# A change to a kernel

A Trainium2 kernel in Tile. Each change is traced through the code before it is run; then its result is given, and at the end why.

## The inputs

From the reference program:

~~~python
D_MODEL = 2048
BATCH = 1
SEQ = 256
DEPTH = 2
MIX_WIDTH = D_MODEL
N_MLSTM_HEADS = 4
MLSTM_HEAD_DIM = MIX_WIDTH // 2 // N_MLSTM_HEADS
MLSTM_WIDTH = N_MLSTM_HEADS * MLSTM_HEAD_DIM
N_RET_HEADS = 4
RET_HEAD_DIM = MIX_WIDTH // 2 // N_RET_HEADS
RET_WIDTH = N_RET_HEADS * RET_HEAD_DIM
CONV_WIDTH = 4
GATE_SOFTCAP = 15.0
CHUNK = 128
ROPE_BASE = 10000.0
EVEN_IN_WIDTH = 4 * MLSTM_WIDTH + 2 * N_MLSTM_HEADS + 4 * RET_WIDTH
N_ATTN_HEADS = 16
ATTN_HEAD_DIM = MIX_WIDTH // N_ATTN_HEADS
N_IDX_HEADS = 16
IDX_HEAD_DIM = 64
MAX_TOPK = 256
Q_BLOCK = 128
ODD_IN_WIDTH = (N_ATTN_HEADS * ATTN_HEAD_DIM + 2 * ATTN_HEAD_DIM
                + N_IDX_HEADS * IDX_HEAD_DIM + IDX_HEAD_DIM + N_IDX_HEADS)
REL_BUCKETS = 32
REL_MAX_DISTANCE = 128
D_FF = 4 * D_MODEL
N_EVEN = (DEPTH + 1) // 2
N_ODD = DEPTH // 2
EPS = 1e-6
kernel_name = "hybrid_mlstm_retention_dsa_trunk"
_drawn_inputs = setup_inputs
def setup_inputs(seed: int = 0) -> dict:
    key = jax.random.key(seed)
    ks = jax.random.split(key, 20)
    f32 = jnp.float32
    nrm = lambda k, shp: jax.random.normal(k, shp, f32)
    gate_b = jnp.concatenate([
        0.1 * nrm(ks[10], (N_EVEN, N_MLSTM_HEADS)),
        jnp.linspace(3.0, 6.0, N_MLSTM_HEADS, dtype=f32)[None, :] + 0.1 * nrm(ks[11], (N_EVEN, N_MLSTM_HEADS)),
    ], axis=-1)
    return {
        "x": nrm(ks[0], (BATCH, SEQ, D_MODEL)),
        "c": nrm(ks[1], (BATCH, D_MODEL)),
        "ada_w": nrm(ks[2], (DEPTH, D_MODEL, 6 * D_MODEL)) * D_MODEL ** -0.5,
        "ada_b": 0.01 * nrm(ks[3], (DEPTH, 6 * D_MODEL)),
        "norm1_g": 1.0 + 0.02 * nrm(ks[4], (DEPTH, D_MODEL)),
        "norm2_g": 1.0 + 0.02 * nrm(ks[5], (DEPTH, D_MODEL)),
        "mlp_w1": nrm(ks[6], (DEPTH, D_MODEL, D_FF)) * D_MODEL ** -0.5,
        "mlp_w2": nrm(ks[7], (DEPTH, D_FF, D_MODEL)) * D_FF ** -0.5,
        "even_w_in": nrm(ks[8], (N_EVEN, D_MODEL, EVEN_IN_WIDTH)) * D_MODEL ** -0.5,
        "even_conv_w": nrm(ks[9], (N_EVEN, CONV_WIDTH, 2 * MLSTM_WIDTH)) * CONV_WIDTH ** -0.5,
        "even_gate_b": gate_b,
        "even_head_norm_g": 1.0 + 0.02 * nrm(ks[12], (N_EVEN, N_MLSTM_HEADS + N_RET_HEADS, MLSTM_HEAD_DIM)),
        "even_w_out": nrm(ks[13], (N_EVEN, MIX_WIDTH, D_MODEL)) * MIX_WIDTH ** -0.5,
        "odd_w_in": nrm(ks[14], (N_ODD, D_MODEL, ODD_IN_WIDTH)) * D_MODEL ** -0.5,
        "odd_q_norm_g": 1.0 + 0.02 * nrm(ks[15], (N_ODD, ATTN_HEAD_DIM)),
        "odd_k_norm_g": 1.0 + 0.02 * nrm(ks[16], (N_ODD, ATTN_HEAD_DIM)),
        "odd_w_out": nrm(ks[17], (N_ODD, MIX_WIDTH, D_MODEL)) * MIX_WIDTH ** -0.5,
        "rel_bias": 0.5 * nrm(ks[18], (REL_BUCKETS, N_ATTN_HEADS)),
    }
def setup_inputs(seed=0):
    import zlib
    import numpy as np
    out = dict(_drawn_inputs(seed))
    spreads = {}
    factors = {'norm1_g': 3.724,
     'even_head_norm_g': 6.058,
     'odd_q_norm_g': 8.0,
     'odd_k_norm_g': 8.0,
     'rel_bias': 4.139}
    for name, (base, spread) in spreads.items():
        noise = np.random.default_rng([zlib.crc32(name.encode()), seed]).standard_normal(out[name].shape)
        drawn = base * np.exp(spread * noise) if base else spread * noise
        out[name] = __import__('jax').numpy.asarray(drawn.astype(out[name].dtype))
    for name, factor in factors.items():
        out[name] = (out[name] * factor).astype(out[name].dtype)
    return out
~~~

## The kernel

This version passes the check below. Parts that the changes do not touch are left out, as marked.

~~~python
import math
from contextlib import ExitStack
import numpy as np
import concourse.bass as bass
import concourse.tile as tile
from concourse import mybir
from concourse._compat import with_exitstack
F32 = mybir.dt.float32
F32R = mybir.dt.float32r
I32 = mybir.dt.int32
AF = mybir.ActivationFunctionType
OP = mybir.AluOpType
AX = mybir.AxisListType
PSUM = bass.MemoryType.PSUM
DRAM = bass.MemoryType.DRAM
P = 128
T = 256
D = 2048
KT = D // P
DFF = 8192
EPS = 1e-6
NEG = -3.0e38
TAKEN = -3.4e38
# ... lines 24 to 28 left out
def _cuts(d):
    out, o = {}, 0
    for n, w in d.items():
        out[n] = (o, w)
        o += w
    return out, o
# ... lines 35 to 68 left out
def bcast(ap, n):
    a = [list(s) for s in ap.ap]
    return bass.AP(tensor=ap.tensor, offset=ap.offset, ap=[a[0], [0, n]] + a[1:])
def back(ap):
    a = [list(s) for s in ap.ap]
    return bass.AP(tensor=ap.tensor, offset=ap.offset + a[1][1] - 1, ap=[a[0], [-1, a[1][1]]])
@with_exitstack
def tile_trunk(ctx: ExitStack, tc: tile.TileContext, io, out):
    nc = tc.nc
    V, S, G, PE, SP = nc.vector, nc.scalar, nc.gpsimd, nc.tensor, nc.sync
    keep = ctx.enter_context(tc.tile_pool(name="keep", bufs=1))
    hsp = ctx.enter_context(tc.tile_pool(name="hsp", bufs=18))
    wp = ctx.enter_context(tc.tile_pool(name="wp", bufs=3))
    tmp = ctx.enter_context(tc.tile_pool(name="tmp", bufs=3))
    small = ctx.enter_context(tc.tile_pool(name="small", bufs=4))
    lin = ctx.enter_context(tc.tile_pool(name="lin", bufs=4, space=PSUM))
    mix = ctx.enter_context(tc.tile_pool(name="mix", bufs=1, space=PSUM))
    dram = ctx.enter_context(tc.tile_pool(name="dram", bufs=1, space=DRAM))
    free = [0, 1, 2, 3]
    def bank(which=None):
        if which is None:
            which = free.pop(0)
            free.append(which)
        return mix.tile([P, 512], F32, tag=f"M{which}", name=f"M{which}")
    def lbank():
        return lin.tile([P, 512], F32, tag="L", name="L")
    def sums(n):
        return [lbank() if i < 4 else bank(i - 4) for i in range(n)]
    def mm(o, a, b, start=True, stop=True):
        PE.matmul(o, a, b, start=start, stop=stop, skip_group_check=True)
    c0o, c0w = _cuts(_C0)
    c0 = keep.tile([P, c0w], F32, name="c0")
    SP.dma_start(c0, io["c0"])
    ident, ones = c0[:, 0:128], c0[:, 128:256]
    one1 = c0[:, 128:129]
    epsc = keep.tile([P, 1], F32, name="epsc")
    V.memset(epsc, EPS)
    adab = io["ada_b"].rearrange("l (r p) -> l r p", p=P)
    prm = keep.tile([P, 384], F32, name="prm")
    x = io["x"][0]
    xT = keep.tile([P, KT, T], F32, name="xT")
    mod = [keep.tile([P, 96], F32, name=f"mod{l}") for l in range(2)]
    acol = keep.tile([P, 2, 2, KT], F32, name="acol")
    cond = keep.tile([P, KT], F32, name="cond")
    rows_of = [
        [(adab[0], 96), (io["c"][0].rearrange("(r p) -> r p", p=P), 16),
         (io["even_head_norm_g"][0].rearrange("h (r p) -> (h r) p", p=P), 16)],
        [(adab[1], 96), (io["norm1_g"][0].rearrange("(r p) -> r p", p=P), 16),
         (io["norm2_g"][0].rearrange("(r p) -> r p", p=P), 16)],
        [(io["norm1_g"][1].rearrange("(r p) -> r p", p=P), 16),
         (io["norm2_g"][1].rearrange("(r p) -> r p", p=P), 16),
         (io["even_conv_w"][0].rearrange("j (r p) -> (j r) p", p=P), 64),
         (io["odd_q_norm_g"], 1), (io["odd_k_norm_g"], 1)],
    ]
    def load_rows(i):
        r = tmp.tile([P, P], F32, tag="rows", bufs=3, name="rows")
        o = 0
        for ap, n in rows_of[i]:
            SP.dma_start(r[o:o + n, :], ap)
            o += n
        return r, o
    def put_rows(i, r, n):
        b = bank()
        PE.transpose(b[:, 0:n], r[0:n, :], ident[0:n, 0:n])
        V.tensor_copy(prm[:, i * 128:i * 128 + n], b[:, 0:n])
    bada = [prm[:, 0:96], prm[:, 128:224]]
# ... lines 135 to 139 left out
    def newton(y, v, a):
        V.tensor_tensor(a, y, y, op=OP.mult)
        V.scalar_tensor_tensor(a, a, -0.5, v, op0=OP.mult, op1=OP.mult)
        V.scalar_tensor_tensor(y, a, 1.5, y, op0=OP.add, op1=OP.mult)
    def rsqrt(y, v, n):
        a = small.tile([P, 16], F32, tag="rs_a", name="rs_a")[:, :n]
        V.tensor_scalar(y.bitcast(I32), v.bitcast(I32), 1, None, op0=OP.logical_shift_right)
        V.tensor_scalar(y.bitcast(I32), y.bitcast(I32), -1, 0x5F3759DF, op0=OP.mult, op1=OP.add)
        for _ in range(3):
            newton(y, v, a)
    def st(n, tag):
        return small.tile([P, 16], F32, tag=tag, name=tag)[:, :n]
    def spread(cols, which=None):
        dg = tmp.tile([P, T], F32, tag="diag", bufs=2, name="diag")
        for t in range(2):
            V.tensor_scalar(dg[:, t * P:(t + 1) * P], ident, cols[:, t:t + 1], None, op0=OP.mult)
        b = bank(which)
        mm(b[:, 0:T], ones, dg)
        return b[:, 0:T]
    def hs_tile():
        return hsp.tile([P, 2 * T], F32R, tag="hs", name="hs")
    def split_to_hs(src):
        h = hs_tile()
        S.copy(h[:, 0:T], src)
        V.tensor_tensor(h[:, T:2 * T], src, h[:, 0:T].bitcast(F32), op=OP.subtract)
        return h
    def wsplit(raw, n):
        wh = wp.tile([P, 1024], F32R, tag="wh", name="wh")
        wl = wp.tile([P, 1024], F32R, tag="wl", name="wl")
        with tc.high_priority(offset=60):
            S.copy(wh[:, :n], raw[:, :n])
            V.tensor_tensor(wl[:, :n], raw[:, :n], wh[:, :n].bitcast(F32), op=OP.subtract)
        return wh, wl
    def wload(W, k0, kper, cols):
        w = sum(c1 - c0_ for c0_, c1 in cols)
        raw = wp.tile([P, 1024], F32, tag="raw", bufs=4, name="raw")
        rv = raw[:, :kper * w].rearrange("p (k c) -> p k c", k=kper)
        o = 0
        for a, b in cols:
            SP.dma_start(rv[:, :, o:o + b - a],
                         W[k0 * P:(k0 + kper) * P, a:b].rearrange("(k p) c -> p k c", p=P))
            o += b - a
        return wsplit(raw, kper * w)
    def tmul(o, h, wh, wl, c, m, start, stop):
        mm(o[0:m, 0:2 * T], wh[:, c:c + m], h[:, 0:2 * T], start=start, stop=False)
        mm(o[0:m, 0:T], wl[:, c:c + m], h[:, 0:T], start=False, stop=stop)
    def linear(W, nk, kper, cols, hget, plan, evac, banks, stag=1, fill=None):
        w = sum(b - a for a, b in cols)
        bs = [None] * len(plan)
        batch = []
        steps = list(range(0, nk, kper))
        for i, k0 in enumerate(steps):
            batch.append((k0, wload(W, k0, kper, cols)))
            if fill is not None:
                fill()
            if len(steps) - 1 - i < stag and i != len(steps) - 1:
                continue
            hh = {k: hget(k) for kb, _ in batch for k in range(kb, kb + kper)}
            for j, tl in enumerate(plan):
                if bs[j] is None:
                    bs[j] = banks(j)
                for q, (c, m) in enumerate(tl):
                    for kb, (wh, wl) in batch:
                        for kk in range(kper):
                            k = kb + kk
                            f = tmul if len(tl) == 1 else nmul2(q)
                            f(bs[j], hh[k], wh, wl, kk * w + c, m, k == 0 and q == 0, k == nk - 1)
                if k == nk - 1:
                    evac(j, bs[j])
            batch = []
    def nmul2(q):
        qs = slice(q * T, (q + 1) * T)
        def f(o, h, wh, wl, c, m, start, stop):
            mm(o[0:m, qs], wh[:, c:c + m], h[:, 0:T], start=start, stop=False)
            mm(o[0:m, qs], wh[:, c:c + m], h[:, T:2 * T], start=False, stop=False)
            mm(o[0:m, qs], wl[:, c:c + m], h[:, 0:T], start=False, stop=stop)
        return f
    PAIRS = [[(0, P), (P, P)], [(2 * P, P), (3 * P, P)]]
    def linear_n(W, nk, kper, c0_, hget, evac, fill=None):
        bs = [lbank() for _ in range(2)]
        for k0 in range(0, nk, kper):
            wh, wl = wload(W, k0, kper, [(c0_, c0_ + 512)])
            if fill is not None:
                fill()
            for t in range(2):
                for kk in range(kper):
                    k = k0 + kk
                    nmul(bs[t], hget(k), t, wh[:, kk * 512:(kk + 1) * 512], wl[:, kk * 512:(kk + 1) * 512],
                         k == 0, k == nk - 1)
        for t in range(2):
            evac(t, bs[t])
    def nmul(o, h, t, wh, wl, start, stop):
        hi = h[:, t * P:(t + 1) * P]
        lo = h[:, T + t * P:T + (t + 1) * P]
        mm(o, hi, wh, start=start, stop=False)
        mm(o, hi, wl, start=False, stop=False)
        mm(o, lo, wh, start=False, stop=stop)
    def put_sum(dst, b, m=P):
        t = tmp.tile([P, T], F32, tag="half", name="half")
        S.copy(t[0:m], b[0:m, T:2 * T])
        V.tensor_tensor(dst, b[0:m, 0:T], t[0:m], op=OP.add)
    def row_sums(dst, tiles, func=AF.Copy, which=None):
        b = bank(which)
        for i, t in enumerate(tiles):
            PE.transpose(b[:, i * P:(i + 1) * P], t, ident)
        for i in range(len(tiles)):
            j = tmp.tile([P, P], F32, tag="junk", bufs=2, name="junk")
            S.activation(j, b[:, i * P:(i + 1) * P], func, accum_out=dst[:, i:i + 1])
    def ada_cols(l, acc, c, hf):
        ks = slice(c * KT + 8 * hf, c * KT + 8 * hf + 8)
        cs = st(8, "adac")
        for q in range(2):
            row_sums(cs[:, 4 * q:4 * q + 4], [acc[:, j * P:(j + 1) * P] for j in range(4 * q, 4 * q + 4)], which=3)
        V.tensor_tensor(mod[l][:, ks], cs, bada[l][:, ks], op=OP.add)
        if c in (1, 4):
            n = c // 3
            V.scalar_tensor_tensor(acol[:, l, n, 8 * hf:8 * hf + 8], mod[l][:, ks], 1.0,
                                   ngain[l, n][:, 8 * hf:8 * hf + 8], op0=OP.add, op1=OP.mult)
    def ada_steps(chunks):
        for l, c in chunks:
            for hf in range(2):
                acc = wp.tile([P, 1024], F32, tag="acc", bufs=2, name="acc")
                for kr in range(KT):
                    r = wp.tile([P, 1024], F32, tag="ada", bufs=2, name="ada")
                    cs = c * D + hf * 1024
                    SP.dma_start(r, io["ada_w"][l, kr * P:(kr + 1) * P, cs:cs + 1024])
                    if kr == 0:
                        V.tensor_scalar(acc, r, cond[:, kr:kr + 1], None, op0=OP.mult)
                    else:
                        V.scalar_tensor_tensor(acc, r, cond[:, kr:kr + 1], acc, op0=OP.mult, op1=OP.add)
                    if kr == KT - 1:
                        ada_cols(l, acc, c, hf)
                    yield
    class Fill:
        def __init__(self, chunks, slots):
            self.g = ada_steps(chunks)
            self.n = 32 * len(chunks)
            self.rate = self.n / max(1, slots - 2)
            self.due = 0.0
            self.done = 0
        def __call__(self):
            self.due += self.rate
            while self.done < min(self.n, int(self.due)):
                next(self.g)
                self.done += 1
        def flush(self):
            for _ in self.g:
                pass
    def shift(l, c):
        return mod[l][:, c * KT:(c + 1) * KT]
    class Norm:
        def __init__(self):
            self.acc = tmp.tile([P, T], F32, tag="ssq", bufs=1, name="ssq")
            self.n = 0
            self.last = []
        def add(self, k):
            s = tmp.tile([P, T], F32, tag="sq", bufs=3, name="sq")
            S.activation(s, xT[:, k, :], AF.Square)
            if self.n == 0:
                V.tensor_copy(self.acc, s)
            elif self.n < KT - 2:
                V.tensor_tensor(self.acc, self.acc, s, op=OP.add)
            else:
                self.last.append(s)
            if self.n == 9:
                w = st(1, "warm")
                S.activation(w, s[:, 0:1], AF.Sqrt)
            self.n += 1
        def finish(self, l, n):
            b = bank()
            mm(b[:, 0:T], ones, self.acc, start=True, stop=False)
            mm(b[:, 0:T], ones, self.last[0], start=False, stop=False)
            mm(b[:, 0:T], ones, self.last[1], start=False, stop=True)
            y = tmp.tile([P, T], F32, tag="nm", bufs=1, name="nm")
            v, a = (tmp.tile([P, T], F32, tag="sq", bufs=3, name="sq") for _ in range(2))
            S.activation(y, b[:, 0:T], AF.Sqrt, scale=1.0 / D, bias=epsc)
            V.tensor_scalar(v, b[:, 0:T], 1.0 / D, EPS, op0=OP.mult, op1=OP.add)
            V.reciprocal(y, y)
            newton(y, v, a)
            rb = y
            sh = shift(l, 3 * n)
            hs = []
            for k in range(KT):
                t = tmp.tile([P, T], F32, tag="half", name="half")
                V.scalar_tensor_tensor(t, xT[:, k, :], acol[:, l, n, k:k + 1], rb, op0=OP.mult, op1=OP.mult)
                h = hs_tile()
                S.activation(h[:, 0:T], t, AF.Identity, bias=sh[:, k:k + 1])
                V.scalar_tensor_tensor(h[:, T:2 * T], t, sh[:, k:k + 1], h[:, 0:T].bitcast(F32),
                                       op0=OP.add, op1=OP.subtract)
                hs.append(h)
            return hs
    def residual(W, nk, hget, gate, norm, groups, stag, fill):
        k0 = 0
        for plan, banks in groups:
            n = sum(len(tl) for tl in plan)
            first = [k0 + sum(len(tl) for tl in plan[:j]) for j in range(len(plan))]
            def evac(j, b, plan=plan, first=first):
                for q in range(2):
                    k = first[j] + (q if len(plan[j]) == 2 else 0)
                    V.scalar_tensor_tensor(xT[:, k, :], b[:, q * T:(q + 1) * T], gate[:, k:k + 1], xT[:, k, :],
                                           op0=OP.mult, op1=OP.add)
                    if norm is not None and (q == 1 or len(plan[j]) == 2):
                        norm.add(k)
            linear(W, nk, 1, [(k0 * P, (k0 + n) * P)], hget, plan, evac, banks, stag=stag, fill=fill)
            k0 += n
    def out_groups():
        plan = [[(2 * j * P, P), ((2 * j + 1) * P, P)] for j in range(4)]
        return [(plan, lambda j: lbank())] * 2
    def mlp_groups():
        plan = [[(6 * P, P), (7 * P, P)]] + [[(j * P, P)] for j in range(6)]
        plan = plan[1:] + plan[:1]
        return [(plan, lambda j: lbank() if j < 4 else bank(j - 4))] * 2
    def mlp(l, hs, fill1, fill2, norm):
        with ExitStack() as es:
            zp = es.enter_context(tc.tile_pool(name=f"z{l}", bufs=1))
            z = [None] * (DFF // P)
            rot_ = [0]
            def banks1(j):
                rot_[0] += 1
                i = rot_[0] % 7
                return lbank() if i < 4 else bank(i - 4)
            free[:] = [3]
            for g in range(DFF // 512):
                def evac(j, b, g=g):
                    a = tmp.tile([P, T], F32, tag="half", name="half")
                    put_sum(a, b)
                    zt = zp.tile([P, T], F32, tag=f"z{4 * g + j}", name="z")
                    V.scalar_tensor_tensor(zt, a, 0.0, a, op0=OP.max, op1=OP.mult)
                    z[4 * g + j] = zt
                linear(io["mlp_w1"][l], KT, 2, [(g * 512, (g + 1) * 512)], lambda k: hs[k],
                       [[(j * P, P)] for j in range(4)], evac, banks1, fill=fill1)
            if fill1 is not None:
                fill1.flush()
            residual(io["mlp_w2"][l], DFF // P, lambda k: split_to_hs(z[k]), shift(l, 5), norm, mlp_groups(), 2,
                     fill2)
            if fill2 is not None:
                fill2.flush()
            free[:] = [0, 1, 2, 3]
    wE = io["even_w_in"][0]
    v_of = {}
    hs = [None] * KT
    mixs = ExitStack()
    vp = mixs.enter_context(tc.tile_pool(name="vp", bufs=3))
    gp = mixs.enter_context(tc.tile_pool(name="gp", bufs=1))
    emat = []
    def vtile():
        v = vp.tile([P, 2, 2, 260], F32, tag="v", name="v")
        G.memset(v[:, :, :, 256:257], 1.0)
        return v
    def put_v(v, t, b):
        S.copy(v[:, t, :, 0:256], b.rearrange("p (h c) -> p h c", h=2))
    with ExitStack() as es:
        sp0 = es.enter_context(tc.tile_pool(name="start", bufs=1))
        r0, n0 = load_rows(0)
        turns = ["wh", "wl"] * 2 + ["raw"] * 4 + ["wh", "wl"]
        def wraw(name="raw"):
            tag = turns.pop(0)
            turns.append(tag)
            return wp.tile([P, 1024], F32, tag=tag, bufs=4 if tag == "raw" else 3, name=name)
        xn = [[wraw("xn") for _ in range(2)] for _ in range(2)]
        for t in range(2):
            for q in range(2):
                SP.dma_start(xn[t][q], x[t * P:(t + 1) * P, q * 1024:(q + 1) * 1024])
        rows = [load_rows(i) for i in (1, 2)]
        put_rows(0, r0, n0)
        S.activation(cond, prm[:, 96:112], AF.Silu)
        for i in (1, 2):
            put_rows(i, *rows[i - 1])
        ss, v, r = st(4, "nv"), st(2, "nw"), st(2, "nr")
        for t in range(2):
            for q in range(2):
                junk = wp.tile([P, 1024], F32, tag="acc", bufs=2, name="junk")
                S.activation(junk, xn[t][q], AF.Square, accum_out=ss[:, 2 * q + t:2 * q + t + 1])
        V.tensor_tensor(v, ss[:, 0:2], ss[:, 2:4], op=OP.add)
        V.tensor_scalar(v, v, 1.0 / D, EPS, op0=OP.mult, op1=OP.add)
        rsqrt(r, v, 2)
        for q in range(2):
            for t in range(2):
                V.tensor_scalar(xn[t][q], xn[t][q], r[:, t:t + 1], None, op0=OP.mult)
            for k in range(0, 8, 2):
                b = bank()
                for i in range(4):
                    PE.transpose(b[:, i * P:(i + 1) * P],
                                 xn[i % 2][q][:, (k + i // 2) * P:(k + i // 2 + 1) * P], ident)
                S.copy(xT[:, 8 * q + k:8 * q + k + 2, :].rearrange("p k t -> p (k t)"), b)
        free[:] = [3]
        def cond_pair(pr):
            acc = sp0.tile([P, 2, T], F32, tag="acc0", bufs=2, name="acc0")
            for kq in range(4):
                ar = sp0.tile([P, 4, 2, T], F32, tag="ar", bufs=4, name="ar")
                for c in range(2):
                    SP.dma_start(ar[:, :, c, :],
                                 io["ada_w"][0, kq * 512:(kq + 1) * 512, c * D + pr * T:c * D + (pr + 1) * T]
                                 .rearrange("(k p) c -> p k c", p=P))
                for kr in range(4):
                    cc = cond[:, kq * 4 + kr:kq * 4 + kr + 1]
                    if kq == 0 and kr == 0:
                        V.tensor_scalar(acc, ar[:, kr], cc, None, op0=OP.mult)
                    else:
                        V.scalar_tensor_tensor(acc, ar[:, kr], cc, acc, op0=OP.mult, op1=OP.add)
            cs = st(4, "adac")
# ... lines 441 to 448 left out
            for k in (2 * pr, 2 * pr + 1):
                hf = sp0.tile([P, T], F32, tag="hf", bufs=8, name="hf") if k < HALF else tmp.tile([P, T], F32, tag="half", name="half")
                S.activation(hf, xT[:, k, :], AF.Identity, scale=acol[:, 0, 0, k:k + 1], bias=shift(0, 0)[:, k:k + 1])
                hs[k] = split_to_hs(hf)
                out[k] = hf
            return out
        HALF = KT // 2
        for s in range(3):
            v_of[s] = vtile()
        q0 = vp.tile([P, 2 * T], F32, tag="q0", bufs=1, name="q0")
        wcols = [(2048, 3072), (6152, 6664), (0, 256)]
        nb = sums(6)
        nb = [nb[2 * i:2 * i + 2] for i in range(3)]
        q0b = bank(2)
        hfs = {}
        for pr in range(HALF // 2):
            ws = {}
            hfs.update(cond_pair(pr))
            for k in (2 * pr, 2 * pr + 1):
                ws[k] = [wraw() for _ in range(2)]
                for i, o, (a, b) in zip((0, 1, 1), (0, 0, 512), wcols):
                    SP.dma_start(ws[k][i][:, o:o + b - a], wE[k * P:(k + 1) * P, a:b])
            for k in (2 * pr, 2 * pr + 1):
                w, hf = ws[k], hfs[k]
# ... lines 473 to 476 left out
                for e in range(2):
                    mm(q0b[:, e * T:(e + 1) * T], w[1][:, 512 + e * P:512 + (e + 1) * P], hf,
                       k == 0 and e == 0, k == HALF - 1)
        for s in range(3):
            for t in range(2):
                put_v(v_of[s], t, nb[s][t])
        S.copy(q0, q0b)
        fill = Fill([(0, 2), (0, 3), (0, 4)], 104)
        expm = gp.tile([P, 2, 4], F32, name="expm")
        c1o, c1w = _cuts(_C1)
        c1 = sp0.tile([P, c1w], F32, name="c1")
        cneg, tri = c1[:, 0:256], c1[:, 256:384]
        selr = c1[0:4, 384:896]
        def gates():
            gb = small.tile([8, 1], F32, tag="gb", bufs=1, name="gb")
            SP.dma_start(gb, io["even_gate_b"].rearrange("o g -> g o"))
            V.tensor_scalar(gb, gb, 1.0 / 15.0, None, op0=OP.mult)
            wg = tmp.tile([P, KT, 8], F32, tag="diag", bufs=2, name="wg")
            SP.dma_start(wg, wE[:, 4096:4104].rearrange("(k p) c -> p k c", p=P))
            wgh, wgl = wsplit(wg.rearrange("p k c -> p (k c)"), KT * 8)
            gbk = bank()
            for k in range(KT):
                tmul(gbk, hs[k], wgh, wgl, k * 8, 8, k == 0, k == KT - 1)
            gl = sp0.tile([8, 2, T], F32, name="gl")
            gr, ls = gl[:, 0, :], gl[:, 1, :]
# ... lines 502 to 506 left out
            gc = gp.tile([P, 2, 16], F32, name="gc")
            b = bank()
            for t in range(2):
                PE.transpose(b[:, t * 16:t * 16 + 8], gr[:, t * P:(t + 1) * P], ident[0:8, 0:8])
                PE.transpose(b[:, t * 16 + 8:t * 16 + 16], ls[:, t * P:(t + 1) * P], ident[0:8, 0:8])
            V.tensor_copy(gc.rearrange("p a b -> p (a b)"), b[:, 0:32])
            lfc = gp.tile([P, 2, 4], F32, name="lfc")
            V.tensor_scalar(lfc, gc[:, :, 12:16], -1.0, None, op0=OP.mult)
            b = bank()
            mm(b[:, 0:4], tri, lfc[:, 0, :])
            mm(b[:, 4:8], ones, lfc[:, 0, :], start=True, stop=False)
            mm(b[:, 4:8], tri, lfc[:, 1, :], start=False, stop=True)
            bc = gp.tile([P, 2, 4], F32, name="bc")
            V.tensor_copy(bc.rearrange("p a b -> p (a b)"), b[:, 0:8])
            ac = gp.tile([P, 2, 4], F32, name="ac")
            V.tensor_tensor(ac, gc[:, :, 0:4], bc, op=OP.subtract)
            b = bank()
            for t in range(2):
                PE.transpose(b[0:4, t * P:(t + 1) * P], ac[:, t, :], ident)
            mt = sp0.tile([4, 2, T], F32, name="mt")
            m0, m1 = mt[:, 0, :], mt[:, 1, :]
            V.tensor_scalar(m0, b[0:4, 0:T], 0.0, None, op0=OP.max)
            d = 1
            while d < T:
# ... lines 531 to 533 left out
                d *= 2
            b = bank()
            for t in range(2):
                PE.transpose(b[:, t * 4:t * 4 + 4], m0[:, t * P:(t + 1) * P], ident[0:4, 0:4])
            V.tensor_tensor(expm.rearrange("p a b -> p (a b)"), b[:, 0:8], bc.rearrange("p a b -> p (a b)"), op=OP.add)
            S.activation(expm, expm, AF.Exp, scale=-1.0)
            for h in range(4):
                b = bank()
                mm(b[:, 0:T], selr[:, h * P:(h + 1) * P], m0)
                E = gp.tile([P, 384], F32, tag=f"E{h}", name="E")
# ... lines 544 to 546 left out
                S.activation(E[:, T:], E[:, T:], AF.Exp, bias=ac[:, 1, h:h + 1])
                emat.append(E)
        qk = sums(7)
        for k in range(KT):
            if k >= 12:
                fill()
                fill()
            if k == 8:
                SP.dma_start(c1, io["c1"])
                gates()
            for i in range(2):
                c = 256 + 896 * i
                if k < 8:
                    w = wraw()
                    SP.dma_start(w[:, 0:896], wE[k * P:(k + 1) * P, c:c + 896])
                else:
                    w = wload(wE, k, 1, [(c, c + 896)])
                for j in range(7):
                    g = 7 * i + j
                    o, a, z = qk[g // 2], k == 0 and g % 2 == 0, k == KT - 1
                    if k < 8:
                        mm(o[:, g % 2 * T:g % 2 * T + T], w[:, j * P:(j + 1) * P], hfs[k], a, z)
                    else:
                        nmul2(g % 2)(o, hs[k], *w, j * P, P, a, z)
            if k % 2 == 1 and k < HALF:
                hfs.update(cond_pair((HALF + k - 1) // 2))
    mp = mixs.enter_context(tc.tile_pool(name="mp", bufs=1))
    c2o, c2w = _cuts(_C2)
    c2 = mp.tile([P, c2w], F32, name="c2")
    SP.dma_start(c2, io["c2"])
    cos, sin = c2[:, 0:256], c2[:, 256:512]
    y = [None] * KT
    def mix_head(hd, qt, kt, v, gate, weight, ml):
        b = bank()
        for dd in range(2):
            mm(b[:, 0:T], kt[:, dd, 0:P], qt[:, dd, :], start=dd == 0, stop=dd == 1)
        for dd in range(2):
            mm(b[:, T:T + P], kt[:, dd, P:T], qt[:, dd, P:T], start=dd == 0, stop=dd == 1)
        pt = mp.tile([P, 384], F32, tag="pt", bufs=2, name="pt")
        if ml is not None:
            V.scalar_tensor_tensor(pt, b[:, 0:384], 1.0 / 16.0, weight, op0=OP.mult, op1=OP.mult)
        else:
# ... lines 589 to 599 left out
        yn = mp.tile([P, 2, T], F32, tag="yn", bufs=2, name="yn")
# ... lines 601 to 623 left out
        yt = mp.tile([P, 2, T], F32, tag=f"y{hd}", name="y")
        for e in range(2):
            V.scalar_tensor_tensor(yt[:, e, :], gate[:, e, :], hng[:, 2 * hd + e:2 * hd + e + 1],
                                   tb[:, e * T:(e + 1) * T], op0=OP.mult, op1=OP.mult)
            y[2 * hd + e] = yt[:, e, :]
    def hget(k):
        return hs[k]
    parts = {}
    def have(hd, what, t):
        d = parts.setdefault(hd, {})
        d[what] = t
        if len(d) == 3:
            if hd < 4:
                v, weight, ml = v_of[hd // 2], emat[hd], hd
            else:
                v, weight, ml = v_of[hd // 2], rmask[hd - 4], None
            mix_head(hd, d["q"], d["k"], lambda t: v[:, t, hd % 2, :], d["g"], weight, ml)
    def two(b):
        return b.rearrange("p (e t) -> p e t", e=2)
    def take_o(hd):
        def f(b):
            g = mp.tile([P, 2, T], F32, tag="gate", bufs=3, name="gate")
            S.activation(g, two(b), AF.Sigmoid)
            have(hd, "g", g)
        return f
    def take_g(hd):
        def f(b):
            g = mp.tile([P, 2, T], F32, tag="gate", bufs=3, name="gate")
            S.activation(g, two(b), AF.Silu)
            have(hd, "g", g)
        return f
    def conv(hd, what):
        base = 2 * hd + (8 if what == "k" else 0)
        def f(b, t=None):
            if t is None:
                t = mp.tile([P, 2, T], F32, tag="hraw", bufs=2, name="hraw")
                S.copy(t, two(b))
            c = mp.tile([P, 2, T], F32, tag="cv", bufs=2, name="cv")
# ... lines 662 to 667 left out
            g = mp.tile([P, 2, T], F32, tag="qk", bufs=9, name="qk")
# ... lines 669 to 671 left out
    def rot(hd, what):
        def f(b):
            a = mp.tile([P, 2, T], F32, tag="cv", bufs=2, name="cv")
            t = mp.tile([P, 2, T], F32, tag="hraw", bufs=2, name="hraw")
            V.tensor_tensor(a, two(b), bcast(sin, 2), op=OP.mult)
            V.tensor_tensor(t, two(b), bcast(cos, 2), op=OP.mult)
            g = mp.tile([P, 2, T], F32, tag="qk", bufs=9, name="qk")
            V.tensor_tensor(g[:, 0, :], t[:, 0, :], a[:, 1, :], op=OP.subtract)
            V.tensor_tensor(g[:, 1, :], t[:, 1, :], a[:, 0, :], op=OP.add)
            have(hd, what, g)
        return f
    def segment(*units):
        n = len(units)
        linear(wE, KT, 4 // n, [(c, c + 256) for c, _ in units], hget, PAIRS[:n],
               lambda j, b: units[j][1](b), lambda j: lbank(), fill=fill)
    def u(what, hd):
        if hd < 4:
            c = {"q": 0, "k": 1024, "g": 3072}[what] + 256 * hd
            return (c, take_o(hd) if what == "g" else conv(hd, what))
        c = {"q": 4104, "k": 5128, "g": 7176}[what] + 256 * (hd - 4)
        return (c, take_g(hd) if what == "g" else rot(hd, what))
    qkr = []
    for j in range(7):
        t = mp.tile([P, 2, T], F32, tag=f"y{j}", name="qkr")
        S.copy(t, two(qk[j]))
        qkr.append(t)
    free[:] = [3]
    nb = sums(6)
    nb = [nb[2 * i:2 * i + 2] for i in range(3)]
    q0b = bank(2)
    for k in range(HALF, KT):
        w = [wload(wE, k, 1, wcols[:1]), wload(wE, k, 1, wcols[1:])]
        fill()
        for s in range(3):
            for t in range(2):
                wh, wl = (x_[:, s % 2 * 512:s % 2 * 512 + 512] for x_ in w[s // 2])
                nmul(nb[s][t], hs[k], t, wh, wl, k == HALF, k == KT - 1)
        for e in range(2):
            nmul2(e)(q0b, hs[k], *w[1], 512 + e * P, P, k == HALF and e == 0, k == KT - 1)
        j = k - HALF
        if j < 7:
            conv(*((j + 1, "q") if j < 3 else (j - 3, "k")))(None, qkr[j])
    for s in range(3):
        for t in range(2):
            va = v_of[s][:, t, :, 0:256]
            V.tensor_tensor(va, va, nb[s][t].rearrange("p (h c) -> p h c", h=2), op=OP.add)
    V.tensor_tensor(q0, q0, q0b, op=OP.add)
# ... lines 719 to 722 left out
    v_of[3] = vtile()
    linear_n(wE, KT, 2, 6664, hget, lambda t, b: put_v(v_of[3], t, b), fill=fill)
    rmask = []
    for h in range(4):
        m = gp.tile([P, 384], F32, tag=f"E{h}", name="rmask")
        SP.dma_start(m, io["c4"][:, h * 384:(h + 1) * 384])
        rmask.append(m)
    segment(u("g", 4), u("q", 4))
    for t in range(2):
        for q in range(2):
            xn = wp.tile([P, 1024], F32, tag="raw", bufs=4, name="xn")
            SP.dma_start(xn, x[t * P:(t + 1) * P, q * 1024:(q + 1) * 1024])
            for k in range(0, 8, 4):
                b = bank()
                for i in range(4):
                    PE.transpose(b[:, i * P:(i + 1) * P], xn[:, (k + i) * P:(k + i + 1) * P], ident)
                S.copy(xT[:, 8 * q + k:8 * q + k + 4, t * P:(t + 1) * P], b.rearrange("p (k t) -> p k t", k=4))
    segment(u("k", 4), u("g", 5))
    segment(u("q", 5), u("k", 5))
# ... lines 742 to 745 left out
    def yget(k):
        if k not in ys:
            ys[k] = split_to_hs(y[k])
        return ys[k]
    nrm = Norm()
    residual(io["even_w_out"][0], KT, yget, shift(0, 2), nrm, out_groups(), 3, fill)
    fill.flush()
    mixs.close()
    hs = nrm.finish(0, 1)
    nrm = Norm()
    mlp(0, hs, Fill([(0, 5), (1, 0), (1, 1)], 128), Fill([(1, 2), (1, 3), (1, 4)], 128), nrm)
    hs = nrm.finish(1, 0)
    wO = io["odd_w_in"][0]
    with ExitStack() as es:
        ap = es.enter_context(tc.tile_pool(name="ap", bufs=1))
        c3 = ap.tile([P, 640], F32, name="c3")
        SP.dma_start(c3, io["c3"])
        cq = c3[:, 0:256]
        rb_ = ap.tile([32, 16], F32, name="relb")
        SP.dma_start(rb_, io["rel_bias"])
        b = bank()
        mm(b[0:16, 0:384], rb_, c3[0:32, 256:640])
        bv = ap.tile([16, 384], F32, name="bv")
        V.tensor_copy(bv, b[0:16, 0:384])
        bd = dram.tile([16, 384], F32, name="bd")
        SP.dma_start(bd, bv)
        bias = ap.tile([P, 16, T], F32, name="bias")
        SP.dma_start(bias, bass.AP(tensor=bd[:, :].tensor, offset=bd[:, :].offset,
                                   ap=[[1, P], [384, 16], [1, T]]))
        kT = ap.tile([P, T], F32, name="kT")
        vT = ap.tile([P, T], F32, name="vT")
        ik = ap.tile([P, T], F32, name="ik")
        iwT = ap.tile([16, T], F32, name="iwT")
        vN = ap.tile([P, 2, P], F32, name="vN")
        iw = ap.tile([P, 2, 16], F32, name="iw")
        iqw = []
        def evac_s(j, b):
            if j == 0:
                S.copy(kT, b[:, 0:T])
                V.tensor_copy(vT, b[:, T:2 * T])
                v, f, ms = st(2, "hv"), st(2, "hf"), st(2, "hm")
# ... lines 787 to 792 left out
                V.scalar_tensor_tensor(kT, kT, g, fb, op0=OP.mult, op1=OP.mult)
                tb = bank()
                for t in range(2):
                    PE.transpose(tb[:, t * P:(t + 1) * P], vT[:, t * P:(t + 1) * P], ident)
                V.tensor_copy(vN.rearrange("p a b -> p (a b)"), tb[:, 0:T])
            else:
                S.copy(ik, b[:, 0:T])
                V.tensor_copy(iwT, b[0:16, T:2 * T])
                tb = bank()
                for t in range(2):
                    PE.transpose(tb[:, t * 16:(t + 1) * 16], iwT[:, t * P:(t + 1) * P], ident[0:16, 0:16])
                V.tensor_scalar(iw.rearrange("p a b -> p (a b)"), tb[:, 0:32], 0.25 * 0.125, None, op0=OP.mult)
        linear(wO, KT, 2, [(2048, 2304), (3328, 3392), (3328, 3408)], hget_ := (lambda k: hs[k]),
               [[(0, P), (P, P)], [(2 * P, P), (3 * P, 16)]], evac_s, lambda j: lbank())
        sc1 = ap.tile([P, T], F32, name="sc1")
        sc0 = ap.tile([P, P], F32, name="sc0")
        def evac_iq(base):
            def f(j, b):
                iq2 = ap.tile([P, 2, T], F32, tag="iq", bufs=2, name="iq")
                S.copy(iq2.rearrange("p e t -> p (e t)"), b)
                for e in range(2):
                    index_pair(iq2[:, e, :], base + 2 * j + e)
            return f
        def index_pair(iq, n):
            bb = [bank(), bank()]
            for c0_, c1_, q0, q1 in ((0, T, P, T), (T, 384, 0, P)):
                for hh in range(2):
                    ps = slice(64 * hh, 64 * hh + 64)
                    mm(bb[hh][:, c0_:c1_], iq[ps, q0:q1], ik[ps, 0:c1_ - c0_])
            for hh in range(2):
                r = ap.tile([P, 384], F32, tag="ri", bufs=2, name="ri")
# ... lines 824 to 826 left out
                if hd == 0:
                    V.tensor_scalar(sc1, r[:, 0:T], w1, None, op0=OP.mult)
                    V.tensor_scalar(sc0, r[:, T:384], w0, None, op0=OP.mult)
                else:
                    V.scalar_tensor_tensor(sc1, r[:, 0:T], w1, sc1, op0=OP.mult, op1=OP.add)
                    V.scalar_tensor_tensor(sc0, r[:, T:384], w0, sc0, op0=OP.mult, op1=OP.add)
        for s in range(2):
            linear(wO, KT, 2, [(2304 + 512 * s, 2816 + 512 * s)], hget_, PAIRS, evac_iq(4 * s), lambda j: lbank())
        m8 = ap.tile([P, 8], F32, name="m8")
        nsel = ap.tile([P, 384], F32, name="nsel")
# ... lines 837 to 845 left out
        def attend(hd, qt, rq):
            lb = bank()
            mm(lb[:, 0:T], qt[:, P:T], kT)
            mm(lb[:, T:384], qt[:, 0:P], kT[:, 0:P])
            lg = ap.tile([P, 384], F32, tag="lg", bufs=2, name="lg")
            V.scalar_tensor_tensor(lg[:, 0:T], lb[:, 0:T], rq[:, 1:2], back(bias[:, hd, :]), op0=OP.mult, op1=OP.add)
            V.scalar_tensor_tensor(lg[:, T:], lb[:, T:384], rq[:, 0:1], back(bias[:, hd, 0:P]), op0=OP.mult, op1=OP.add)
            mx, sm = st(2, "mx"), st(2, "sm")
            cut = (slice(0, T), slice(T, 384))
            for i in range(2):
                V.tensor_tensor_reduce(out=lg[:, cut[i]], in0=lg[:, cut[i]], in1=nsel[:, cut[i]], scale=1.0,
                                       scalar=NEG, op0=OP.add, op1=OP.max, accum_out=mx[:, i:i + 1])
            V.tensor_scalar(mx, mx, -1.0, None, op0=OP.mult)
            for i in range(2):
                S.activation(lg[:, cut[i]], lg[:, cut[i]], AF.Exp, bias=mx[:, i:i + 1], accum_out=sm[:, i:i + 1])
            V.reciprocal(sm, sm)
            for i in range(2):
                V.tensor_scalar(lg[:, cut[i]], lg[:, cut[i]], sm[:, i:i + 1], None, op0=OP.mult)
            tb = bank()
            PE.transpose(tb[:, 0:P], lg[:, T:384], ident)
            PE.transpose(tb[:, P:T], lg[:, 0:P], ident)
            PE.transpose(tb[:, T:384], lg[:, P:T], ident)
            pt = ap.tile([P, 384], F32, tag="pt", bufs=2, name="pt")
            S.copy(pt, tb[:, 0:384])
            ob = bank()
            mm(ob[:, 0:T], vN[:, 0, :], pt[:, 0:T], start=True, stop=False)
            mm(ob[:, P:T], vN[:, 1, :], pt[:, T:384], start=False, stop=True)
            o = ap.tile([P, T], F32, tag=f"o{hd}", name="o")
            V.tensor_copy(o, ob[:, 0:T])
            oT[hd] = o
        for s in range(4):
            def evac_q(j, b, s=s):
                qt = ap.tile([P, 2, T], F32, tag="qt", bufs=4, name="qt")
                S.copy(qt.rearrange("p e t -> p (e t)"), b)
                v, f, ms = st(4, "hv"), st(4, "hf"), st(4, "hm")
                row_sums(ms, [qt[:, i // 2, (i % 2) * P:(i % 2 + 1) * P] for i in range(4)], AF.Square)
                V.tensor_scalar(v, ms, 1.0 / 128.0, EPS, op0=OP.mult, op1=OP.add)
                rsqrt(f, v, 4)
                V.tensor_scalar(f, f, 128.0 ** -0.5, None, op0=OP.mult)
                for e in range(2):
                    attend(4 * s + 2 * j + e, qt[:, e, :], f[:, 2 * e:2 * e + 2])
            linear(wO, KT, 2, [(512 * s, 512 * s + 512)], hget_, PAIRS, evac_q, lambda j: lbank())
        os_ = {}
        def oget(k):
            if k not in os_:
                os_[k] = split_to_hs(oT[k])
            return os_[k]
        nrm = Norm()
        residual(io["odd_w_out"][0], KT, oget, shift(1, 2), nrm, out_groups(), 3, None)
    hs = nrm.finish(1, 1)
    mlp(1, hs, Fill([(1, 5)], 100), None, None)
    with ExitStack() as es:
        op_ = es.enter_context(tc.tile_pool(name="op", bufs=4))
        for c in range(4):
            for t in range(2):
                b = lin.tile([P, 512], F32, tag="L", name="L")
                for i in range(4):
                    PE.transpose(b[:, i * P:(i + 1) * P], xT[:, 4 * c + i, t * P:(t + 1) * P], ident)
                o = op_.tile([P, 512], F32, name="o")
                (S.copy if t else V.tensor_copy)(o, b)
                SP.dma_start(out[0, t * P:(t + 1) * P, c * 512:(c + 1) * 512], o)
_INS = ['x', 'c', 'ada_w', 'ada_b', 'norm1_g', 'norm2_g', 'mlp_w1', 'mlp_w2', 'even_w_in', 'even_conv_w',
        'even_gate_b', 'even_head_norm_g', 'even_w_out', 'odd_w_in', 'odd_q_norm_g', 'odd_k_norm_g',
        'odd_w_out', 'rel_bias']
_OUTS = [((1, 256, 2048), 'float32')]
def kernel(**inputs):
    import concourse.bacc as _bacc
    import concourse.tile as _tile
    from concourse import mybir as _mybir
    from concourse.bass_utils import run_bass_kernel_spmd as _run
    nc = _bacc.Bacc("TRN2", target_bir_lowering=False, num_devices=1)
    arrays, args = {}, {}
    for name in _INS:
        a = np.ascontiguousarray(inputs[name])
        arrays[f"in_{name}_dram"] = a
        args[name] = nc.dram_tensor(f"in_{name}_dram", a.shape, _mybir.dt.from_np(a.dtype),
                                    kind="ExternalInput").ap()
    for name, a in shape_constants().items():
        arrays[f"const_{name}_dram"] = a
        args[name] = nc.dram_tensor(f"const_{name}_dram", a.shape, _mybir.dt.from_np(a.dtype),
                                    kind="ExternalInput").ap()
    shape, dtype = _OUTS[0]
    out = nc.dram_tensor("out_0_dram", shape, _mybir.dt.from_np(np.dtype(dtype)), kind="ExternalOutput").ap()
    with _tile.TileContext(nc) as tc:
        tile_trunk(tc, args, out)
    r = _run(nc, [arrays], core_ids=[0])
    return r.results[0]["out_0_dram"]
~~~

## The check

Each version is built for the chip and then run in the instruction-level simulator with its race detector on. The run must end, and the outputs must be finite and agree with the reference within bounds. A version can fail by a data race, a semaphore race, a deadlock, NaN or inf, wrong values, a read of memory that it has not written, or a refusal by the build. The simulator fills memory that was never written with NaN and refuses most reads of bytes that still belong to an earlier tile. Tile gives a tile its slot at its first write; tiles of one tag take their slots in the order in which the code first writes them, while other ready work may be reordered; a deadlock over slots is found when the kernel is built.

## Change 1, to the kernel above

~~~diff
--- before.py
+++ after.py
@@ -328,7 +328,7 @@
                                        op0=OP.add, op1=OP.subtract)
                 hs.append(h)
             return hs
-    def residual(W, nk, hget, gate, norm, groups, stag, fill):
+    def residual(W, nk, hget, gate, norm, groups, stag, fill, done=None):
         k0 = 0
         for plan, banks in groups:
             n = sum(len(tl) for tl in plan)
@@ -340,6 +340,8 @@
                                            op0=OP.mult, op1=OP.add)
                     if norm is not None and (q == 1 or len(plan[j]) == 2):
                         norm.add(k)
+                    if done is not None and (q == 1 or len(plan[j]) == 2):
+                        done(k)
             linear(W, nk, 1, [(k0 * P, (k0 + n) * P)], hget, plan, evac, banks, stag=stag, fill=fill)
             k0 += n
     def out_groups():
@@ -349,7 +351,7 @@
         plan = [[(6 * P, P), (7 * P, P)]] + [[(j * P, P)] for j in range(6)]
         plan = plan[1:] + plan[:1]
         return [(plan, lambda j: lbank() if j < 4 else bank(j - 4))] * 2
-    def mlp(l, hs, fill1, fill2, norm):
+    def mlp(l, hs, fill1, fill2, norm, done=None):
         with ExitStack() as es:
             zp = es.enter_context(tc.tile_pool(name=f"z{l}", bufs=1))
             z = [None] * (DFF // P)
@@ -370,8 +372,8 @@
                        [[(j * P, P)] for j in range(4)], evac, banks1, fill=fill1)
             if fill1 is not None:
                 fill1.flush()
-            residual(io["mlp_w2"][l], DFF // P, lambda k: split_to_hs(z[k]), shift(l, 5), norm, mlp_groups(), 2,
-                     fill2)
+            residual(io["mlp_w2"][l], DFF // P, lambda k: split_to_hs(z[k]), shift(l, 5), norm, mlp_groups(),
+                     6 if done else 2, fill2, done)
             if fill2 is not None:
                 fill2.flush()
             free[:] = [0, 1, 2, 3]
@@ -893,17 +895,20 @@
         nrm = Norm()
         residual(io["odd_w_out"][0], KT, oget, shift(1, 2), nrm, out_groups(), 3, None)
     hs = nrm.finish(1, 1)
-    mlp(1, hs, Fill([(1, 5)], 100), None, None)
-    with ExitStack() as es:
-        op_ = es.enter_context(tc.tile_pool(name="op", bufs=4))
-        for c in range(4):
-            for t in range(2):
-                b = lin.tile([P, 512], F32, tag="L", name="L")
-                for i in range(4):
-                    PE.transpose(b[:, i * P:(i + 1) * P], xT[:, 4 * c + i, t * P:(t + 1) * P], ident)
-                o = op_.tile([P, 512], F32, name="o")
-                (S.copy if t else V.tensor_copy)(o, b)
-                SP.dma_start(out[0, t * P:(t + 1) * P, c * 512:(c + 1) * 512], o)
+    ready = set()
+    def put_out(k):
+        ready.add(k)
+        c = k // 4
+        if not all(i in ready for i in range(4 * c, 4 * c + 4)):
+            return
+        o = wp.tile([P, 1024], F32, tag="ada", bufs=2, name="o")
+        for t in range(2):
+            b = bank(3) if c < 2 or (c == 2 and t == 0) else lbank()
+            for i in range(4):
+                PE.transpose(b[:, i * P:(i + 1) * P], xT[:, 4 * c + i, t * P:(t + 1) * P], ident)
+            (S.copy if t else V.tensor_copy)(o[:, t * 512:(t + 1) * 512], b)
+            SP.dma_start(out[0, t * P:(t + 1) * P, c * 512:(c + 1) * 512], o[:, t * 512:(t + 1) * 512])
+    mlp(1, hs, Fill([(1, 5)], 100), None, None, put_out)
 _INS = ['x', 'c', 'ada_w', 'ada_b', 'norm1_g', 'norm2_g', 'mlp_w1', 'mlp_w2', 'even_w_in', 'even_conv_w',
         'even_gate_b', 'even_head_norm_g', 'even_w_out', 'odd_w_in', 'odd_q_norm_g', 'odd_k_norm_g',
         'odd_w_out', 'rel_bias']
~~~

### Trace

1. The hunks, in order.
   - `residual` gains `done=None`.
   - `evac` calls `done(k)` after the write of `xT[:, k, :]`.
   - `mlp` gains `done`.
   - The second MLP matmul of a layer with `done` takes `stag` 6, not 2. This touches tags `raw` (4 slots), `wh` and `wl` (3 each), and `hs` (18).
   - The final output block and its pool `op` go. `put_out` replaces them, using tag `ada` (2 slots), bank M3 through `bank(3)`, and tag `L` (4 banks).
   - `mlp(1, ...)` now passes `put_out`.

2. Names and defaults. `put_out` is defined before `mlp(1, ...)` and closes over `ready`, `wp`, `bank`, `lbank`, `xT`, `ident` and `out`. `wp`, `mix` and `lin` belong to `ctx`, so they stay open. `mlp(0, ...)` passes no `done`, so `6 if done else 2` gives 2. The call in the odd block also leaves `done` None. A function object is truthy, so layer 1 gets 6.

3. Are the right k values reported, each after its last write? `mlp_groups` rotates the plan to six single entries, then the pair, so `first` is [0,1,2,3,4,5,6] and then [8,...,14]. A single entry adds both halves of the bank into `xT[:, k, :]`, and the test `q == 1` fires `done(k)` only after the second add. The pair fires at q=0 for 6 and at q=1 for 7, each after its only add. Group 1 gives 0 to 7, group 2 gives 8 to 15. So c=0 completes at j=3 of group 1, c=1 at k=7, c=2 at k=11, c=3 at k=15. Each c fires once, since its last member is reported once. All four column blocks and both row blocks reach `out`.

4. The batch with `stag` 6. `nk` is 64 and `kper` 1, so `steps` has 64 entries. At i=57, 63-57=6 is not below 6, and the step is consumed alone. At i=58 to 62 the value is 5 to 1, and `continue` is taken. At i=63 the batch is consumed, with six entries, k=58 to 63. Before, `stag` 2 batched two, and `out_groups` with 3 batched three, exactly the slots of `wh`.

5. Question: do six `wh` and six `wl` on three slots each make a cycle? `wsplit` for k=61 needs the slot of k=58, freed when every matmul that reads it is done: j=0 to 6, with two q for the pair. In code order j=0 runs k=58 to 63 before j=1 starts, so a strictly traced PE order would put the j=0, k=61 matmul ahead of the j=1, k=58 matmul and wait for ever. The matmul of j=1, k=58 does not depend on it, however: it needs `wh` 58, `hh[58]` and its own bank. That bank was taken at k=0, because `bs[j]` is kept through the loop; L covers j=0 to 3, and M0 to M2 cover j=4 to 6. All seven accumulators therefore stay open, and no bank has to be obtained. Ready work may be reordered, so k=58, 59, 60 can run on all seven banks while the k=61 matmuls wait.

6. The same wait traced on the other engines. After k=58 is read by all seven, its slots free and `S.copy` with `V.tensor_tensor` fill `wh` and `wl` for k=61; then 59 gives 62 and 60 gives 63, in first-write order. `raw` has four slots: 58 to 60 are freed by their splits and 61, 62, 63 fit without needing a matmul. The `hs` tiles come from `split_to_hs(z[k])`, traced after the blocked `wh` copies on the ACT and DVE streams. They are other ready work and depend on no later `wh`; six of them fit in 18 slots. `evac` of j=0 follows k=63, which follows only those releases. The slot graph is acyclic. What remains is whether the scheduler takes the j=1 work around the blocked j=0 work; its stated reordering says that it may.

7. Accumulation under that reorder. Within one bank, the k order is held by write dependencies. `start` is true only at k==0 and q==0, `stop` at k==63. For the pair, q=0 traces k=58 to 63 before q=1 in the same bank.

8. That ordering reopens step 5: the pair's q=1, k=58 matmul also reads `wh` 58, and it is traced after q=0, k=63 in the same bank. Does a same-bank dependency force q=1, k=58 behind q=0, k=61? If so, `wh` 58 could not free and a true cycle would exist. The two q halves write columns 0:256 and 256:512, disjoint bytes. The Trainium skill's PSUM page says that matmuls complete in program order on one engine and that first_mm clears bits over the bank; only k=0 carries the flag here. Both halves write from one engine, PE, so no cross-engine bank conflict asks for serialization, and no byte overlaps. The q=1 matmuls thus have no data edge to q=0, k=61 and may go ahead.

9. PSUM in `put_out`. `bank(3)` passes `which`, so `free` is untouched. M3 is otherwise used by `ada_cols`, whose `fill1` is flushed before `residual`; `fill2` is None. M3 for t=1 waits on the t=0 copy. For c=2, t=1, `lbank()` is the fifth L of group 2: it takes the bank of j=0, whose evac is traced earlier and needs nothing from `put_out`. For c=3 the two L tiles take the banks of j=1 and j=2. In group 1 only M3 is used, so group 2's four L tiles wait only on group 1's evacs.

10. Transposes write 4 x 128 fp32 columns, 2 KiB, one bank. Each clears bits, but nothing accumulates there; the skill's PSUM page accepts four flagged transposes in one bank. The copies run on DVE (t=0) and ACT (t=1) after all four writes.

11. Tile `o` is `[P, 1024]` F32 in tag `ada`, the shape that the tag already has, so no growth. V writes columns 0:512, S writes 512:1024, and each DMA reads the half just written. Every byte read is written. Four `o` tiles share two slots, released by their DMAs. DMA rows and columns match the old block.

12. Weighing. Output indexing, banks and bytes are all closed. The riskiest access is the `wh` write for k=61 on the slot of k=58; it is closed by `if bs[j] is None`, which leaves seven accumulators open so every reader of k=58 can run. Forecast: it passes, with a build deadlock as the main alternative, should the two halves of the pair's bank be kept in traced order.

Verdict before the run: it passes the check (chance of passing: 60 in 100).

### Result

The version deadlocked.

~~~text
DeadlockException: Deadlock detected!
Tile wh_22840 (needed by I-22842, InstTensorCopy from kernel.py::170) is waiting for a slot of tag 'wh' (without tag= or offset=, a tile's tag is its name) of pool 'wp' (bufs=3); all of that tag's slots are held by wh_22822, wh_22828, wh_22834.
Tile hs_23363 (needed by I-23364, InstTensorCopy from kernel.py::163) is waiting for a slot of tag 'hs' (without tag= or offset=, a tile's tag is its name) of pool 'hsp' (bufs=18); all of that tag's slots are held by hs_22856, hs_22859, hs_22862, hs_22865, hs_22868, hs_22871, hs_23032, hs_23066, hs_23093, hs_23120, hs_23147, hs_23174, hs_23201, hs_23228, hs_23255, hs_23282, hs_23309, hs_23336.
Tile raw_23060 (needed by I-23061, InstDMACopy from kernel.py::179) is waiting for a slot of tag 'raw' (without tag= or offset=, a tile's tag is its name) of pool 'wp' (bufs=4); all of that tag's slots are held by raw_22838, raw_22844, raw_22850, raw_23026.
If the tiles on a line above must be live at the same time, raise bufs= for their tag or give some of them another tag.
  line 934, in kernel: with _tile.TileContext(nc) as tc:
~~~

## Trying a fix

In group 1, `stag` 6 batches k=58 to 63. `wh_22822`, `wh_22828` and `wh_22834` hold k=58 to 60; `wh_22840` is k=61. The plan's last entry is the pair, whose q loop encloses the k loop: q=1, k=58 is traced after q=0, k=61, in one bank. Step 8 let q=1 pass for disjoint columns, but queue order in the bank holds it back, so `wh` 58 stays read and k=61 gets no slot. `raw_22838`, `raw_22844` and `raw_22850` wait for their splits; with `raw_23026` they block `raw_23060`. The `hs` line is also downstream: six tiles of this batch and twelve of group 2. `6 if done else 2` set it off. A batch must fit three `wh` and three `wl` slots; raising `bufs` costs scarce SBUF beside 64 `z` tiles, so the batch is cut to three.

~~~diff
--- before.py
+++ after.py
@@ -374,5 +374,5 @@
                 fill1.flush()
             residual(io["mlp_w2"][l], DFF // P, lambda k: split_to_hs(z[k]), shift(l, 5), norm, mlp_groups(),
-                     6 if done else 2, fill2, done)
+                     3 if done else 2, fill2, done)
             if fill2 is not None:
                 fill2.flush()
~~~

With 3, i=61 and i=62 continue and i=63 consumes k=61 to 63: three `wh`, three `wl` and three `raw` tiles, each within its slots, so both q halves can run in traced order. `out_groups` already uses 3 with pairs. The early output stays. The remaining risk is `put_out`, never reached before: M3, the fifth to seventh L tiles and two `ada` slots; each waits only on evacuations or output DMAs traced earlier. Chance of passing: 90 in 100.

The patched version passed the check.

The run confirms that a final batch of three builds and passes; it was not run on a chip. The patch cures the fault for the check and gives up the batch of six. Which matmul closed the cycle is not shown. "scarce SBUF" was not counted. "each waits only on evacuations or output DMAs traced earlier" is false: the first `o` tiles and M3 also wait on readers of the `fill1` tiles, and M3 on `put_out` copies.

## Why change 1 failed

The rule that decides is slots against tiles in a batch, and it comes from the code. In `linear`, `wload` runs before the test `len(steps) - 1 - i < stag`, so every `wh` and `wl` tile of a batch is written ahead of its first matmul, and a slot frees only after all its readers. With more tiles than slots, and a plan that walks the whole batch more than once, the readers of the first tile must overtake matmuls that wait for a later one. Two TensorE accesses to one PSUM bank keep their queue order, so in the pair's bank the q=1 matmul of k=58 cannot overtake the q=0 matmul of k=61. Before the change `stag` was at most 3, which fits.

On a chip. The build stops while the instructions are being ordered, so no program exists and nothing reaches a chip.

The trace in hindsight. Step 4 had counted the batch and noted that three matched "exactly the slots of `wh`". Step 8 raised the deciding question and closed it wrongly with "disjoint bytes" and "no data edge", though it cited matmuls completing in program order. No printed line licensed the swap.

Step 5's conclusion that k=58 to 60 "can run on all seven banks" and step 6's "The slot graph is acyclic" leaned on the same assumption and are false for the pair's bank. So did step 12: `if bs[j] is None` keeps seven accumulators open, but that does not make "every reader of k=58 can run" true. Whether the single-entry banks alone would also have stuck was not run.

The closures on `put_out`, its banks and its `ada` tile are not contradicted by the runs; the patched version keeps that code and passed.

To carry over. When a change enlarges a batch of loads issued before their matmuls, compare its tile count with the tag's `bufs`. Where it is larger, do not count on matmuls into one bank overtaking those traced before them to free a slot.
